# A change to a kernel

A Trainium2 kernel in raw Bass. Each change is traced through the code before it is run; then its result is given, and at the end why.

## The inputs

From the reference program:

~~~python
D_MODEL = 1024
BATCH = 1
SEQ = 512
DEPTH = 1
D_MIX = D_MODEL
HEAD_DIM = 64
GDN_HEADS = (D_MIX // 2) // HEAD_DIM
GDN_WIDTH = GDN_HEADS * HEAD_DIM
CONV_K = 4
CHUNK = 64
SWA_Q_HEADS = (D_MIX // 2) // HEAD_DIM
SWA_KV_HEADS = 2
SWA_GROUP = SWA_Q_HEADS // SWA_KV_HEADS
SWA_Q_WIDTH = SWA_Q_HEADS * HEAD_DIM
SWA_KV_WIDTH = SWA_KV_HEADS * HEAD_DIM
WINDOW = 128
BLOCK = 128
ROPE_THETA = 10000.0
N_GROUPS = 4
EXPERTS_PER_GROUP = 8
N_EXPERTS = N_GROUPS * EXPERTS_PER_GROUP
TOP_K = 2
D_EXPERT = D_MODEL // 4
EPS = 1e-6
IN_WIDTHS = (GDN_WIDTH, GDN_WIDTH, GDN_WIDTH, GDN_WIDTH, GDN_HEADS, GDN_HEADS,
             SWA_Q_WIDTH, SWA_KV_WIDTH, SWA_KV_WIDTH)
IN_WIDTH = sum(IN_WIDTHS)
MIX_OUT_WIDTH = GDN_WIDTH + SWA_Q_WIDTH
CTX_LEN = 256
GRID_W = 64
MIX_W = 2 * D_MODEL
SSD_HEADDIM = 64
SSD_W = 3 * MIX_W // 4
SSD_HEADS = SSD_W // SSD_HEADDIM
SSD_GROUPS = 4
SSD_HPG = SSD_HEADS // SSD_GROUPS
SSD_STATE = 128
SSD_CONV = 5
SSD_CHUNK = 128
N_EXPERTS_2 = 32
def setup_inputs(seed=0):
    out = dict(first_inputs(seed))
    for name, value in second_inputs(seed + 1).items():
        if name != "x":
            out[name + "_2"] = value
    return out
def setup_inputs(seed=0):
    import zlib
    import numpy as np
    out = dict(_drawn_inputs(seed))
    spreads = {}
    factors = {'b_ada': 3.31,
     'q_norm': 4.955,
     'k_norm': 5.755,
     'sinks': 64.0,
     'b_group': 8.0,
     'b_router': 7.848,
     'ctx_2': 6.586,
     'c_ctx_2': 5.926,
     'b_mod_2': 3.155,
     'norm1_w_2': 4.957,
     'norm2_w_2': 10.822,
     'conv_b_2': 25.744,
     'd_skip_2': 200.0,
     'ssd_norm_w_2': 17.064,
     'pool_scale_2': 3.242,
     'router_b_2': 16.623,
     'b1_2': 25.157,
     'b2_2': 64.0,
     'final_norm_w_2': 23.489}
    for name, (base, spread) in spreads.items():
        noise = np.random.default_rng([zlib.crc32(name.encode()), seed]).standard_normal(out[name].shape)
        drawn = base * np.exp(spread * noise) if base else spread * noise
        out[name] = jnp.asarray(drawn.astype(out[name].dtype))
    for name, factor in factors.items():
        out[name] = (out[name] * factor).astype(out[name].dtype)
    return out
~~~

## The kernel

This version passes the check below. Parts that the changes do not touch are left out, as marked.

~~~python
from contextlib import ExitStack
import numpy as np
import concourse.bass as bass
from concourse import mybir
F32 = mybir.dt.float32
I32 = mybir.dt.int32
ACT = mybir.ActivationFunctionType
ALU = mybir.AluOpType
AX = mybir.AxisListType
P = 128
D = 1024
T = 512
CTX = 256
KT = D // P
# ... lines 15 to 17 left out
HD = 64
WIN = 128
# ... lines 20 to 24 left out
SSD_H = 24
# ... lines 26 to 28 left out
XT = SSD_W // P
# ... lines 30 to 35 left out
E = 32
FF1 = 256
FF2 = 1024
TOP1 = 2
TOP2 = 4
# ... lines 41 to 43 left out
MAXB = TOP2 * T // P + E - 1 + 1
RING = 4
# ... lines 46 to 51 stand in the diff
        out[name] = (at, width)
        at += width
    return out, at
CONST, CONST_W = columns(
# ... lines 56 to 58 left out
VEC, VEC_W = columns(
# ... lines 60 to 63 left out
ROW, ROW_W = columns(
    [("a_log", GH), ("dt_bias", GH), ("g_out", HD), ("sinks", SH), ("b_rt", 4 + E),
     ("a_log2", DT_C), ("dt_bias2", DT_C), ("b_rt2", E)])
def shape_constants():
    c = np.zeros((P, CONST_W), np.float32)
    def put(name, a):
        at, w = CONST[name]
# ... lines 71 to 89 left out
    first = inside & (kj >= WIN)
# ... lines 91 to 109 left out
    half = HD // 2
# ... lines 111 to 116 left out
class Core:
    def __init__(self, nc, ctx, a):
        self.nc, self.ctx, self.a = nc, ctx, a
        self.cst = self.sb("cst", [P, CONST_W])
        self.vec = self.sb("vec", [P, VEC_W])
# ... lines 122 to 124 left out
        self.ring = self.sb("ring", [P, RING, PIECE])
        self.mod1 = self.sb("mod1", [P, 48])
        self.mod2 = self.sb("mod2", [P, 48, 2])
        self.gain = self.sb("gain", [P, 5, KT])
        self.ps = [ctx.enter_context(nc.psum_tensor(f"bank{i}", [P, 512], F32)) for i in range(8)]
# ... lines 130 to 135 stand in the diff
    def sb(self, name, shape, dt=F32):
        return self.ctx.enter_context(self.nc.sbuf_tensor(name, shape, dt))
    def sem(self, name):
        self.phase_sems.append(self.nc.alloc_semaphore(name))
        return self.phase_sems[-1]
    def end(self):
        self.nc.clear_and_free_semaphores(self.phase_sems)
        self.nc.all_engine_barrier()
        self.phase_sems = []
    def c(self, name, lo=0, hi=None):
        at, w = CONST[name]
        return self.cst[:, at + lo:at + (w if hi is None else hi)]
    def v(self, name, lo=0, hi=None):
        at, w = VEC[name]
        return self.vec[:, at + lo:at + (w if hi is None else hi)]
    def r(self, name, lo=0, hi=None):
        at, w = ROW[name]
        return self.row[:, at + lo:at + (w if hi is None else hi)]
    def send_pieces(self, sp, upto):
        while self.sent < min(upto, len(self.pieces)):
            i = self.sent
            if i >= RING:
                sp.wait_ge(self.used, i - RING + 1)
            src = self.pieces[i]
            w = src.shape[-1]
            dst = self.ring[:, i % RING, 0:KT * w].rearrange("p (k n) -> p k n", k=KT)
            sp.dma_start(dst, src).then_inc(self.loaded[i % RING], 16)
            self.sent += 1
    def piece(self, pe, i):
        pe.wait_ge(self.loaded[i % RING], 16 * (i // RING + 1))
        w = self.pieces[i].shape[-1]
        return self.ring[:, i % RING, 0:KT * w].rearrange("p (k n) -> p k n", k=KT)
    def piece_done(self):
        one = self.c("one")
        self.nc.tensor.matmul(self.ps[7][0:1, 0:1], one, one, start=True, stop=True).then_inc(self.used, 1)
def bc(ap, n):
    return ap.unsqueeze(2).to_broadcast([ap.shape[0], ap.shape[1], n])
def bm(ap, n):
    return ap.unsqueeze(1).to_broadcast([ap.shape[0], n, ap.shape[1]])
def g4(ap, n=4):
    return ap.rearrange("p (h n) -> p h n", h=n)
# ... lines 177 to 237 stand in the diff
                        (k.mod2[:, 8:16, 0], "g1_2"), (k.mod2[:, 32:40, 0], "g2_2"),
                        (k.mod2[:, 8:16, 1], "g1_2"))):
                    dve.scalar_tensor_tensor(k.gain[:, n, :], scale, 1.0, k.v(g), ALU.add, ALU.mult)
    k.end()
def norm_phase(k, name, src, dst, n, gain, shift, load=None, store=None):
    nc = k.nc
    ss = k.ps[0][:, 0:n]
    with ExitStack() as mem:
        r = mem.enter_context(nc.sbuf_tensor(f"{name}_r", [P, n], F32))
        s_sq, s_ss, s_rt, s_sc, s_st, s_ld = (k.sem(f"{name}_{x}") for x in ("squares", "sum", "root", "scaled", "stored", "src"))
        with nc.Block() as block:
            @block.sync
            def _(sp):
                if load is not None:
                    sp.dma_start(src[:], load).then_inc(s_ld, 16)
                if store is not None:
                    for kk in range(KT):
                        sp.wait_ge(s_sc, kk + 1)
                        sp.dma_start(store[kk * P:(kk + 1) * P, :], dst[:, kk, 0:n]).then_inc(s_st, 16)
                    sp.wait_ge(s_st, 16 * KT)
# ... lines 258 to 270 left out
            def _(pe):
                for kk in range(KT):
                    pe.wait_ge(s_sq, kk + 1)
                    last = nc.tensor.matmul(ss, k.c("ones"), dst[:, kk, 0:n], start=kk == 0, stop=kk == KT - 1)
                last.then_inc(s_ss, 1)
            @block.vector
            def _(dve):
                dve.wait_ge(s_rt, 1)
                dve.reciprocal(r[:], r[:])
                dve.drain()
                for kk in range(KT):
                    dve.scalar_tensor_tensor(dst[:, kk, 0:n], src[:, kk, 0:n], gain(kk), r[:], ALU.mult, ALU.mult).then_inc(s_sc, 1)
    k.end()
def project1_phase(k, t, first):
    nc = k.nc
    units = [("conv", m) for m in range(12)] + [("z", i) for i in range(NT)] + \
            [("sq", m) for m in range(4)] + [("sk", g) for g in range(SKV)] + [("vab", i) for i in range(NT)]
    piece_of = {"z": first + 3, "sq": first + 4, "sk": first + 5, "vab": first + 5}
    last_use = {11: True, 15: True, 19: True, 25: True, 3: True, 7: True}
# ... lines 290 to 300 stand in the diff
                    if u >= NB:
                        old = u - NB
                        if units[old][0] == "conv":
                            pe.wait_ge(s_cv, old + 1)
                        else:
                            pe.wait_ge(s_act, old - 12 + 1)
# ... lines 307 to 320 left out
                    last.then_inc(s_mm, 1)
                    if u in last_use:
# ... lines 323 to 328 stand in the diff
                    dve.wait_ge(s_mm, m + 1)
                    if m >= 2:
                        dve.wait_ge(s_silu, m - 1)
# ... lines 332 to 338 left out
                    last.then_inc(s_cv, 1)
            @block.scalar
            def _(act):
                for m in range(12):
                    act.wait_ge(s_cv, m + 1)
                    act.activation(t["qkv"][:, m, :], cv[:, m % 2, :], ACT.Silu).then_inc(s_silu, 1)
# ... lines 345 to 359 left out
def head_norm_phase(k, t):
# ... lines 361 to 363 left out
    with ExitStack() as mem:
        sb = lambda n, s, d=F32: mem.enter_context(nc.sbuf_tensor(n, s, d))
        sq, rt, cos, sin, ang = sb("h_sq", [P, 2, T]), sb("h_rt", [P, 2, T]), sb("h_cos", [P, T]), sb("h_sin", [P, T]), sb("h_ang", [P, T])
        pos, turn, t1 = sb("h_pos", [P, T], I32), sb("h_turn", [P, T]), sb("h_t1", [P, T])
        s_pos, s_sq, s_ss, s_rt, s_nm, s_rot, s_ang, s_trig, s_fin, s_rin = (
            k.sem(f"h_{n}") for n in ("pos", "sq", "ss", "root", "normed", "rotated", "angle", "trig", "free", "root_in"))
        with nc.Block() as block:
            @block.sync
            def _(sp):
                sp.dma_start(pos[:], k.a["pos"].to_broadcast([P, T])).then_inc(s_pos, 16)
            @block.scalar
            def _(act):
# ... lines 376 to 380 left out
                for m, (x, kind) in enumerate(tiles):
# ... lines 382 to 388 left out
                    act.activation(rt[:, m % 2, :], k.ps[m % 2][:, :], ACT.Sqrt,
                                   scale=1.0 if kind[0] == "l" else 1.0 / HD, bias=k.c("eps")).then_inc(s_rt, 1)
            @block.tensor
            def _(pe):
# ... lines 393 to 397 left out
                for m in range(8, len(tiles)):
                    pe.wait_ge(s_nm, m + 1)
                    if m >= 10:
                        pe.wait_ge(s_fin, m - 9)
# ... lines 402 to 408 stand in the diff
                dve.wait_ge(s_pos, 16)
                dve.tensor_copy(turn[:], pos[:])
                dve.drain()
                dve.tensor_scalar(ang[:], turn[:], k.c("freq"), None, ALU.mult)
                dve.drain()
# ... lines 414 to 422 stand in the diff
                    dve.scalar_tensor_tensor(t1[:], turn[:], -c2, t1[:], ALU.mult, ALU.add)
                    dve.drain()
                    dve.scalar_tensor_tensor(t1[:], turn[:], -c3, t1[:], ALU.mult, ALU.add)
# ... lines 426 to 450 left out
        sb = lambda n, s: mem.enter_context(nc.sbuf_tensor(n, s, F32))
# ... lines 452 to 517 left out
                        dve.tensor_copy(Tm[:, w], bm(k.c("ident"), 4))
# ... lines 519 to 597 left out
        sb = lambda n, s: mem.enter_context(nc.sbuf_tensor(n, s, F32))
# ... lines 599 to 605 left out
            def _(pool):
                for c in range(NT):
                    if c >= 1:
                        pool.wait_ge(s["smm"], c)
                    pool.tensor_tensor(H8(kd[:]), H8(t["kvt"][:, 0, c, :]), bc(t["dec"][:, 1, c, :], HD), ALU.mult).then_inc(s["kd"], 1)
            @block.scalar
            def _(act):
                for c in range(NT):
                    act.wait_ge(s["fin"], c + 1)
                    act.activation(st[:], st[:], ACT.Sqrt, scale=1.0 / HD, bias=k.c("eps")).then_inc(s["rt"], 1)
                    act.wait_ge(s["tmm"], c + 1)
                    act.activation(t["mix"][:, 0:4, c * P:(c + 1) * P], g4(k.ps[5][:, :]), ACT.Copy).then_inc(s["tsb"], 1)
# ... lines 618 to 635 left out
                    dve.tensor_tensor(g4(r[:]), g4(k.ps[4][:, :]), bm(k.c("block"), 4), ALU.mult)
# ... lines 637 to 675 left out
                        last = nc.tensor.transpose(k.ps[5][:, m * P:(m + 1) * P], o[:, m * P:(m + 1) * P], k.c("ident"))
# ... lines 677 to 682 left out
        sb = lambda n, s: mem.enter_context(nc.sbuf_tensor(n, s, F32))
        sc, pT = sb("a_sc", [P, 2, 2, 2 * WIN]), sb("a_pT", [P, 2, 4, P])
        mx, nmx, den, snk = (sb(f"a_{n}", [P, 2, 2]) for n in ("mx", "nmx", "den", "snk"))
        out = sb("a_out", [P, 2, GW])
# ... lines 687 to 727 left out
                            last = nc.tensor.transpose(k.ps[7][:, m * P:(m + 1) * P], out[:, n % 2, m * P:(m + 1) * P], k.c("ident"))
# ... lines 729 to 777 left out
    s_mm, s_sb = k.sem(f"{name}_mm"), k.sem(f"{name}_sb")
    with nc.Block() as block:
        @block.sync
        def _(sp):
            k.send_pieces(sp, keep)
# ... lines 783 to 798 left out
        def _(dve):
            for u in range(KT):
                dve.wait_ge(s_mm, u + 1)
                dve.scalar_tensor_tensor(k.xT[:, u, :], k.ps[u % 4][:, :], gate(u), k.xT[:, u, :], ALU.mult, ALU.add).then_inc(s_sb, 1)
    k.end()
def router_phase(k, name, t, w_src, n_logits, top, b_row, hier):
    nc = k.nc
    with ExitStack() as mem:
        sb = lambda n, s, d=F32: mem.enter_context(nc.sbuf_tensor(f"{name}_{n}", s, d))
# ... lines 808 to 814 left out
        cnt, blk, tot, beg = sb("cnt", [P, E]), sb("blk", [P, 4, E]), sb("tot", [P, E]), sb("beg", [P, E])
        pos, sl = sb("pos", [P, NT, E]), sb("sl", [P, top, NT])
        cmp_, tabf = sb("cmp", [P, 64, E]), sb("tabf", [P, 64])
        zero = sb("zero", [P, E])
        names = ("w", "lmm", "tmm", "tsb", "row", "gexp_in", "gexp", "exp_in", "exp", "asg", "rank", "slots", "sent")
        s = {n: k.sem(f"{name}_{n}") for n in names}
        with nc.Block() as block:
            @block.sync
            def _(sp):
                sp.dma_start(wr[:], w_src).then_inc(s["w"], 16)
            @block.tensor
            def _(pe):
# ... lines 827 to 832 left out
                for n in range(2 * NT):
                    i, half = divmod(n, 2)
# ... lines 835 to 837 left out
                        last = nc.tensor.transpose(k.ps[2 + n % 2][:, j * P:(j + 1) * P], k.hT[:, 4 * half + j, i * P:(i + 1) * P], k.c("ident"))
# ... lines 839 to 846 left out
            def _(act):
                for n in range(2 * NT):
                    i, half = divmod(n, 2)
# ... lines 850 to 857 left out
            def _(dve):
                def run(i):
                    dve.drain()
                    return i
# ... lines 862 to 920 left out
                for n in range(top):
                    run(dve.tensor_tensor(key[:], oh[:, n], pos[:], ALU.mult))
                    run(dve.tensor_reduce(sl[:, n, :], key[:], AX.X, ALU.add))
                dve.tensor_copy(t["slots"][:, 0:top, :], sl[:]).then_inc(s["slots"], 1)
                run(dve.tensor_tensor(cmp_[:], bm(tot[:], 64), bc(k.c("slot"), E), ALU.is_le))
# ... lines 926 to 1037 stand in the diff
                            f = j * PER + i
# ... lines 1039 to 1083 stand in the diff
                        h, u, g = hb[:, j % 2, :], u1[:, j % 2, :], sg[:, j % 2, :]
                        a = av[:, j * 256:(j + 1) * 256]
                        dve.wait_ge(s["h_mm"], b * NJ + (j + 1))
                        if bb is None:
# ... lines 1088 to 1094 stand in the diff
                            dve.tensor_scalar(h[:, 0:256], h[:, 0:256], LIMIT, None, ALU.min).then_inc(s["g_min"], 1)
                            dve.tensor_scalar(u, h[:, 256:512], LIMIT, -LIMIT, ALU.min, ALU.max)
                            dve.drain()
                            dve.scalar_tensor_tensor(u, u, 1.0, h[:, 0:256], ALU.add, ALU.mult)
# ... lines 1099 to 1115 stand in the diff
    units = [(i, n) for i in range(NT) for n in range(top)]
    with ExitStack() as mem:
        sb = lambda n, s, d=F32: mem.enter_context(nc.sbuf_tensor(f"{name}_{n}", s, d))
        yb, acc = sb("yb", [P, 4, D]), sb("acc", [P, 2, D])
        got = [k.sem(f"{name}_got{i}") for i in range(4)]
        s_used, s_acc, s_mm, s_sb = (k.sem(f"{name}_{n}") for n in ("used", "acc", "mm", "sb"))
        with nc.Block() as block:
            @block.sync
            def _(sp):
                k.send_pieces(sp, keep)
            @block.gpsimd
            def _(pool):
                for u, (i, n) in enumerate(units):
                    if u >= 4:
                        pool.wait_ge(s_used, u - 3)
                    pool.indirect_dma_start(out=yb[:, u % 4, :], out_offset=None, in_=k.a["xs"],
                                            in_offset=bass.IndirectOffsetOnAxis(ap=t["slots"][:, n, i:i + 1], axis=0)).then_inc(got[u % 4], 16)
# ... lines 1133 to 1164 left out
                            last = nc.tensor.transpose(k.ps[2 * (i % 2) + half][:, j * P:(j + 1) * P], acc[:, i % 2, kk * P:(kk + 1) * P], k.c("ident"))
                        last.then_inc(s_mm, 1)
    k.end()
def project2_phase(k, t, hc, first):
    nc = k.nc
    NX = 16
    with ExitStack() as mem:
        cv = mem.enter_context(nc.sbuf_tensor("p2_cv", [P, 2, T + CTX], F32))
        s_mm, s_cv, s_silu, s_dt = (k.sem(f"p2_{n}") for n in ("mm", "conv", "silu", "dt"))
        with nc.Block() as block:
            @block.sync
            def _(sp):
                k.send_pieces(sp, first + 6)
# ... lines 1178 to 1221 left out
            def _(act):
                for m in range(CONV_T):
                    act.wait_ge(s_cv, m + 1)
                    dst = t["mix"][:, m, :] if m < XT else t["bc"][:, m - XT, :]
                    b = k.v("convb2", m, m + 1)
                    last = act.activation(dst, cv[:, m % 2, 0:T], ACT.Silu, bias=b)
                    if m < NX:
                        last = act.activation(t["xc"][:, m, :], cv[:, m % 2, T:T + CTX], ACT.Silu, bias=b)
                    last.then_inc(s_silu, 1)
    k.end()
def ssd_prepare_phase(k, t):
    nc = k.nc
    NTT = NT + NC_
    W = NTT * DT_C
    with ExitStack() as mem:
        sb = lambda n, s, d=F32: mem.enter_context(nc.sbuf_tensor(f"q_{n}", s, d))
# ... lines 1238 to 1243 left out
        ring = k.ring[:].rearrange("p r n -> p (r n)")
        ctok = ring[:, 4096:8192].rearrange("p (i n) -> p i n", i=NC_)
        xw = ring[:, 8192:8192 + 4 * SSD_W].rearrange("p (n c) -> p n c", n=4)
        with nc.Block() as block:
            @block.sync
            def _(sp):
                sp.dma_start(k.a["spill_h"], k.hT[:]).then_inc(s["spill"], 16)
                sp.wait_ge(s["spill"], 16)
            @block.scalar
            def _(act):
# ... lines 1254 to 1259 left out
                for d, b in ((0, 0), (1, 1)):
                    src = k.ps[b][:, 0:W].rearrange("p (i d h) -> p i d h", i=NTT, d=2)[:, :, d, :]
# ... lines 1262 to 1319 left out
                        last = nc.tensor.transpose(k.ps[3 + n % 2][:, q * P:(q + 1) * P], src, k.c("ident"))
# ... lines 1321 to 1465 left out
        sb = lambda n, s, d=F32: mem.enter_context(nc.sbuf_tensor(f"z_{n}", s, d))
# ... lines 1467 to 1473 left out
            def _(sp):
                sp.dma_start(k.hT[:], k.a["spill_h"]).then_inc(s["h"], 16)
                k.send_pieces(sp, first + 1)
                sp.dma_start(k.xT[:], k.a["spill_x"]).then_inc(s["h"], 16)
                sp.dma_start(pw[:], k.a["pool_w"]).then_inc(s["pw"], 16)
                k.send_pieces(sp, first + 4 + RING)
# ... lines 1480 to 1556 left out
def spill_phase(k):
    s_out = k.sem("spilled")
    with k.nc.Block() as block:
        @block.sync
        def _(sp):
# ... lines 1562 to 1588 stand in the diff
        z0 = CONV_T * P + DT_C
# ... lines 1590 to 1595 left out
        table = k.sb("table", [P, 68], I32)
# ... lines 1597 to 1603 stand in the diff
        g = lambda n: (lambda kk: k.gain[:, n, kk:kk + 1])
        norm_phase(k, "n1", k.xT, k.hT, T, g(0), lambda kk: k.mod1[:, kk:kk + 1])
        with ExitStack() as mem:
            def sb(n, s, d=F32):
                t[n] = mem.enter_context(nc.sbuf_tensor(f"t_{n}", s, d))
# ... lines 1609 to 1641 left out
        norm_phase(k, "n2", k.xT, k.hT, T, g(1), lambda kk: k.mod1[:, 24 + kk:25 + kk])
# ... lines 1643 to 1649 stand in the diff
        norm_phase(k, "n3", k.xT, k.hT, T, g(2), lambda kk: k.mod2[:, kk, 0:1])
        with ExitStack() as mem:
            def sb(n, s, d=F32):
                t[n] = mem.enter_context(nc.sbuf_tensor(f"u_{n}", s, d))
# ... lines 1654 to 1683 left out
        norm_phase(k, "n5", k.xT, k.hT, T, g(3), lambda kk: k.mod2[:, 24 + kk, 0:1])
# ... lines 1685 to 1691 stand in the diff
def lay_out(x):
# ... lines 1693 to 1696 left out
    conv = np.asarray(i["conv_w"])[0].reshape(4, 12, P).transpose(2, 1, 0).reshape(P, -1)
    conv2 = np.asarray(i["conv_w_2"])[0].reshape(5, CONV_T, P).transpose(2, 1, 0).reshape(P, -1)
    skip = np.repeat(np.asarray(i["d_skip_2"])[0], HD)
    vec = dict(c=col(i["c"]), c2=col(i["c_2"]), cc2=col(i["c_ctx_2"]), b_ada=col(i["b_ada"]), b_mod=col(i["b_mod_2"]),
# ... lines 1701 to 1708 left out
    w_in = np.asarray(i["w_in"])[0]
    tail = np.concatenate([w_in[:, 2576:2832], w_in[:, 2048:2064]], 1)
    gate, up = np.asarray(i["w_gate"])[0], np.asarray(i["w_up"])[0]
    up1 = np.concatenate([gate, up], 2).reshape(E, KT, P, 512).transpose(0, 2, 1, 3)
    down1 = np.asarray(i["w_down"])[0].reshape(E, 2, P, D).transpose(0, 2, 1, 3)
# ... lines 1714 to 1724 left out
        "w_in": f(w_in), "w_tail": ktile(tail), "w_out": f(np.asarray(i["w_out"])[0]),
# ... lines 1726 to 1737 left out
    for name, shape in (("xs", ((MAXB + 2) * P, D)), ("spill_h", (P, KT, T)), ("spill_x", (P, KT, T))):
# ... lines 1739 to 1749 left out
~~~

## The check

Each version is built for the chip and then run in the instruction-level simulator with its race detector on. The run must end, and the outputs must be finite and agree with the reference within bounds. A version can fail by a data race, a semaphore race, a deadlock, NaN or inf, wrong values, a read of memory that it has not written, or a refusal by the build. The simulator fills memory that was never written with NaN and refuses most reads of bytes that still belong to an earlier tile.

## Change 1, to the kernel above

~~~diff
--- before.py
+++ after.py
@@ -46,6 +46,8 @@
 PIECE = KT * 512
 LEVELS = 7
 TWO_PI = 2.0 * np.pi
+ZERO_W = 256
+MAGIC = 1.5 * 2.0 ** 23
 def columns(parts):
     at, out = 0, {}
     for name, width in parts:
@@ -130,6 +132,8 @@
         self.loaded = [nc.alloc_semaphore(f"piece_loaded{i}") for i in range(RING)]
         self.used = nc.alloc_semaphore("piece_used")
         self.inputs = nc.alloc_semaphore("inputs_loaded")
+        self.zero = self.sb("zero", [P, ZERO_W])
+        self.cleared = nc.alloc_semaphore("slots_cleared")
         self.phase_sems = []
         self.pieces = []
         self.sent = 0
@@ -177,61 +181,82 @@
 def modulation_phase(k):
     nc = k.nc
     NP = 12
+    NX = 4
     with ExitStack() as mem:
         sb = lambda n, s: mem.enter_context(nc.sbuf_tensor(n, s, F32))
         act1 = sb("m_act1", [P, KT])
         act2 = sb("m_act2", [P, KT, 2])
         row1 = sb("m_row1", [1, 6 * D])
-        row2 = sb("m_row2", [2, 6 * D])
-        c_ready, row_sb, col_mm = (k.sem(f"m_{n}") for n in ("c_ready", "row_sb", "col_mm"))
+        acc = sb("m_acc", [P, 2, 2, 512])
+        c_ready, row_mm, row_sb, col_mm, s_acc, s_sum = (k.sem(f"m_{n}") for n in ("c_ready", "row_mm", "row_sb", "col_mm", "acc", "sum"))
         with nc.Block() as block:
             @block.sync
             def _(sp):
                 sp.dma_start(k.vec[:], k.a["vec"]).then_inc(k.inputs, 16)
                 sp.dma_start(k.cst[:], k.a["cst"]).then_inc(k.inputs, 16)
+                k.send_pieces(sp, RING)
                 sp.dma_start(k.row[:], k.a["row"].to_broadcast([P, ROW_W])).then_inc(k.inputs, 16)
-                k.send_pieces(sp, RING)
+                k.send_pieces(sp, 2 * NP + 1)
                 sp.dma_start(k.xT[:], k.a["xT"]).then_inc(k.inputs, 16)
                 k.send_pieces(sp, 2 * NP + RING)
                 sp.wait_ge(k.inputs, 64)
             @block.tensor
             def _(pe):
-                pe.wait_ge(k.inputs, 64)
                 pe.wait_ge(c_ready, 3)
-                for j in range(2 * NP):
-                    w = k.piece(pe, j)
+                for j in range(NP):
+                    w = k.piece(pe, 2 * j)
                     if j >= 2:
                         pe.wait_ge(row_sb, j - 1)
-                    m = 1 if j < NP else 2
                     for kk in range(KT):
-                        lhs = act1[:, kk:kk + 1] if m == 1 else act2[:, kk, :]
-                        last = nc.tensor.matmul(k.ps[j % 2][0:m, :], lhs, w[:, kk, :], start=kk == 0, stop=kk == KT - 1)
-                    last.then_inc(k.used, 1)
-                for b, (rows, m) in enumerate(((row1, 1), (row2, 2))):
-                    pe.wait_ge(row_sb, NP * (b + 1))
-                    for i in range(48):
-                        last = nc.tensor.matmul(k.ps[2 + b][:, m * i:m * i + m], rows[0:m, i * P:(i + 1) * P],
-                                                k.c("ident", 0, m)[0:m, :], start=True, stop=True)
-                    last.then_inc(col_mm, 1)
+                        last = nc.tensor.matmul(k.ps[j % 2][0:1, :], act1[:, kk:kk + 1], w[:, kk, :], start=kk == 0, stop=kk == KT - 1)
+                    last.then_inc(row_mm, 1)
+                    if j >= 1:
+                        pe.wait_ge(row_sb, j)
+                        for i in range(4 * (j - 1), 4 * j):
+                            nc.tensor.matmul(k.ps[2][:, i:i + 1], row1[0:1, i * P:(i + 1) * P], k.c("one")[0:1, :], start=True, stop=True)
+                    k.piece_done()
+                    pe.wait_ge(s_acc, j + 1)
+                    for i in range(4):
+                        for m in range(2 if j < NX else 1):
+                            at = 2 * (4 * j + i) + m
+                            last = nc.tensor.matmul(k.ps[3][:, at:at + 1], acc[:, j % 2, m, i * P:(i + 1) * P], k.c("one"), start=True, stop=True)
+                    last.then_inc(s_sum, 1)
+                    k.piece_done()
+                pe.wait_ge(row_sb, NP)
+                for i in range(4 * (NP - 1), 4 * NP):
+                    last = nc.tensor.matmul(k.ps[2][:, i:i + 1], row1[0:1, i * P:(i + 1) * P], k.c("one")[0:1, :], start=True, stop=True)
+                last.then_inc(col_mm, 1)
             @block.scalar
             def _(act):
-                act.wait_ge(k.inputs, 64)
+                act.wait_ge(k.inputs, 32)
                 act.activation(act1[:], k.v("c"), ACT.Silu).then_inc(c_ready, 1)
                 act.activation(act2[:, :, 0], k.v("c2"), ACT.Silu).then_inc(c_ready, 1)
                 act.activation(act2[:, :, 1], k.v("cc2"), ACT.Silu).then_inc(c_ready, 1)
-                for j in range(2 * NP):
-                    act.wait_ge(k.used, j + 1)
-                    m, rows = (1, row1) if j < NP else (2, row2)
-                    n = j % NP
-                    act.activation(rows[0:m, n * 512:(n + 1) * 512], k.ps[j % 2][0:m, :], ACT.Copy).then_inc(row_sb, 1)
+                for j in range(NP):
+                    act.wait_ge(row_mm, j + 1)
+                    act.activation(row1[0:1, j * 512:(j + 1) * 512], k.ps[j % 2][0:1, :], ACT.Copy).then_inc(row_sb, 1)
             @block.vector
             def _(dve):
-                dve.wait_ge(k.inputs, 64)
+                dve.wait_ge(c_ready, 3)
+                for j in range(NP):
+                    w = k.piece(dve, 2 * j + 1)
+                    if j >= 2:
+                        dve.wait_ge(s_sum, j - 1)
+                    for kk in range(KT):
+                        for m in range(2 if j < NX else 1):
+                            a, cc = acc[:, j % 2, m, :], act2[:, kk, m:m + 1]
+                            if kk == 0:
+                                last = dve.tensor_scalar(a, w[:, kk, :], cc, None, ALU.mult)
+                            else:
+                                last = dve.scalar_tensor_tensor(a, w[:, kk, :], cc, a, ALU.mult, ALU.add)
+                        if kk < KT - 1:
+                            dve.drain()
+                    last.then_inc(s_acc, 1)
                 dve.wait_ge(col_mm, 1)
                 dve.tensor_tensor(k.mod1[:], k.ps[2][:, 0:48], k.v("b_ada"), ALU.add)
-                dve.wait_ge(col_mm, 2)
-                dve.tensor_tensor(k.mod2[:], k.ps[3][:, 0:96].rearrange("p (i m) -> p i m", m=2),
-                                  bc(k.v("b_mod"), 2), ALU.add)
+                col2 = k.ps[3][:, 0:96].rearrange("p (i m) -> p i m", m=2)
+                dve.tensor_tensor(k.mod2[:, :, 0], col2[:, :, 0], k.v("b_mod"), ALU.add)
+                dve.tensor_tensor(k.mod2[:, 0:4 * NX, 1], col2[:, 0:4 * NX, 1], k.v("b_mod", 0, 4 * NX), ALU.add)
                 dve.drain()
                 for n, (scale, g) in enumerate((
                         (k.mod1[:, 8:16], "g_mix"), (k.mod1[:, 32:40], "g_ffn"),
@@ -290,11 +315,14 @@
     NB = 4
     with ExitStack() as mem:
         cv = mem.enter_context(nc.sbuf_tensor("p1_cv", [P, 2, T], F32))
-        s_mm, s_act, s_cv, s_silu = (k.sem(f"p1_{n}") for n in ("mm", "act_free", "conv", "silu"))
+        s_mm, s_act, s_cv, s_silu, s_zero = (k.sem(f"p1_{n}") for n in ("mm", "act_free", "conv", "silu", "zero"))
         with nc.Block() as block:
             @block.sync
             def _(sp):
                 k.send_pieces(sp, first + 8)
+                sp.wait_ge(s_zero, 1)
+                cut = k.a["xs"].rearrange("r (q d) -> (r q) d", d=ZERO_W).rearrange("(b p) d -> p b d", p=P)
+                sp.dma_start(cut, bm(k.zero[:], cut.shape[1])).then_inc(k.cleared, 16)
             @block.tensor
             def _(pe):
                 for u, (kind, m) in enumerate(units):
@@ -323,6 +351,7 @@
                         k.piece_done()
             @block.vector
             def _(dve):
+                dve.memset(k.zero[:], 0.0).then_inc(s_zero, 1)
                 dve.memset(t["swk"][:, :, 0:WIN], 0.0)
                 dve.memset(t["swv"][:, 0, :], 0.0)
                 for m in range(12):
@@ -402,7 +431,6 @@
                     nc.tensor.matmul(k.ps[2 + m % 2][:, :], k.c("rot"), tiles[m][0], start=True, stop=True).then_inc(s_rot, 1)
             @block.vector
             def _(dve):
-                magic = 1.5 * 2.0 ** 23
                 c1 = 6.28125
                 c2 = float(np.float32(np.float32((TWO_PI - c1) * 2 ** 20).astype(np.int64) / 2.0 ** 20))
                 c3 = float(np.float32(TWO_PI - c1 - c2))
@@ -414,9 +442,9 @@
                 for out, quarter in ((sin, 0.0), (cos, 0.25)):
                     dve.tensor_scalar(turn[:], ang[:], 1.0 / TWO_PI, quarter, ALU.mult, ALU.add)
                     dve.drain()
-                    dve.tensor_scalar(turn[:], turn[:], magic, None, ALU.add)
-                    dve.drain()
-                    dve.tensor_scalar(turn[:], turn[:], -magic, None, ALU.add)
+                    dve.tensor_scalar(turn[:], turn[:], MAGIC, None, ALU.add)
+                    dve.drain()
+                    dve.tensor_scalar(turn[:], turn[:], -MAGIC, None, ALU.add)
                     dve.drain()
                     dve.scalar_tensor_tensor(t1[:], turn[:], -c1, ang[:], ALU.mult, ALU.add)
                     dve.drain()
@@ -926,112 +954,126 @@
                 run(dve.tensor_reduce(tabf[:], cmp_[:], AX.X, ALU.add))
                 run(dve.tensor_scalar(tabf[:], tabf[:], float(E - 1), None, ALU.min))
                 dve.tensor_copy(t["table"][:, 0:64], tabf[:])
-                dve.tensor_copy(t["table"][:, 64:65], tot[:, E - 1:E])
+                dve.tensor_scalar(cnt[:, 0:1], tot[:, E - 1:E], -1.0, None, ALU.add)
+                dve.tensor_scalar(cnt[:, 1:2], tot[:, E - 1:E], 0.5, -0.25, ALU.mult, ALU.add)
+                dve.drain()
+                run(dve.tensor_scalar(cnt[:, 1:2], cnt[:, 1:2], MAGIC, None, ALU.add))
+                run(dve.tensor_scalar(cnt[:, 1:2], cnt[:, 1:2], -MAGIC, None, ALU.add))
+                dve.tensor_copy(t["table"][:, 64:66], cnt[:, 0:2])
             @block.gpsimd
             def _(pool):
                 pool.wait_ge(s["slots"], 1)
                 pool.wait_ge(s["tsb"], 2 * NT)
+                pool.wait_ge(k.cleared, 16)
                 for n in range(top):
                     for i in range(NT):
                         pool.indirect_dma_start(out=k.a["xs"], out_offset=bass.IndirectOffsetOnAxis(ap=t["slots"][:, n, i:i + 1], axis=0),
                                                 in_=htok[:, i, :], in_offset=None).then_inc(s["sent"], 16)
                 pool.wait_ge(s["sent"], 16 * top * NT)
     k.end()
-def expert_phase(k, name, t, up, down, bias, ff, min_blocks):
+def expert_phase(k, name, t, up, down, bias, ff, sets, extra_slots):
     nc = k.nc
     NJ = up.shape[0] // E
     ND = down.shape[0] // E
+    NW = NJ + ND
     FK = ff // P
     PER = FK // NJ
     with ExitStack() as mem:
         sb = lambda n, s, d=F32: mem.enter_context(nc.sbuf_tensor(f"{name}_{n}", s, d))
-        extra = sb("extra", [P, 2, PIECE]) if NJ + ND > RING else None
-        slot = lambda j: k.ring[:, j, :] if j < RING else extra[:, j - RING, :]
+        extra = sb("extra", [P, extra_slots, PIECE]) if extra_slots else None
+        slot = lambda n: k.ring[:, n, :] if n < RING else extra[:, n - RING, :]
+        buf = lambda v, j: slot(v * NW + j)
         xg, xt = sb("xg", [P, D]), sb("xt", [P, KT, P])
         hb, u1, sg = sb("hb", [P, 2, 512]), sb("u1", [P, 2, 256]), sb("sg", [P, 2, 256])
         av, at, y = sb("av", [P, ff]), sb("at", [P, FK, P]), sb("y", [P, D])
         bb = sb("bb", [P, 2 * ff + D]) if bias is not None else None
-        names = ("x_in", "h_mm", "h_free", "g_min", "sig", "a_out", "xt_mm", "xt_sb", "at_mm", "at_sb", "y_mm", "y_sb", "y_out", "y_free", "b1_in", "b2_in")
+        sign = sb("sign", [P, 2])
+        names = ("x_in", "h_mm", "h_free", "g_min", "sig", "a_out", "xt_mm", "xt_sb", "at_mm", "at_sb", "y_mm", "y_sb", "y_out", "b1_in", "b2_in")
         s = {n: k.sem(f"{name}_{n}") for n in names}
-        w_in = [k.sem(f"{name}_w{j}_in") for j in range(NJ + ND)]
-        note, sign = sb("note", [P, 2]), sb("sign", [P, 8])
-        count = lambda eng: eng.value_load(t["table"][0:1, 64:65], min_val=min_blocks, max_val=MAXB - 1)
+        w_in = [[k.sem(f"{name}_w{v}_{j}_in") for j in range(NW)] for v in range(sets)]
+        turns = lambda eng: eng.value_load(t["table"][0:1, 63 + sets:64 + sets], min_val=3, max_val=(MAXB - 1) // sets)
         expert = lambda eng, b: eng.value_load(t["table"][0:1, bass.ds(b, 1)], min_val=0, max_val=E - 1)
         ncp = (FK + 3) // 4
         with nc.Block() as block:
             @block.sync
             def _(sp):
-                nb = count(sp)
-                def load(e, j):
+                n = turns(sp)
+                def load(e, v, j):
                     if j < NJ:
                         src = up[bass.ds(e * NJ + j, 1), :, :]
                     else:
                         src = down[bass.ds(e * ND + (j - NJ), 1), :, :]
                     w = src.shape[-1]
-                    sp.dma_start(slot(j)[:, 0:w], src.rearrange("a p n -> p (a n)")).then_inc(w_in[j], 16)
+                    sp.dma_start(buf(v, j)[:, 0:w], src.rearrange("a p n -> p (a n)")).then_inc(w_in[v][j], 16)
                 def load_bias(e, lo, hi, sem):
                     sp.dma_start(bb[:, lo:hi], bias[bass.ds(e, 1), lo:hi].to_broadcast([P, hi - lo])).then_inc(sem, 16)
-                e0 = expert(sp, 0)
-                for j in range(NJ + ND):
-                    load(e0, j)
-                    if j == 0 and bb is not None:
-                        load_bias(e0, 0, 2 * ff, s["b1_in"])
-                if bb is not None:
-                    load_bias(e0, 2 * ff, 2 * ff + D, s["b2_in"])
-                with sp.Fori(1, nb) as b:
+                for b in range(sets):
                     e = expert(sp, b)
-                    for j in range(NJ):
-                        sp.wait_ge(s["h_mm"], b * NJ + (j + 1 - NJ))
-                        load(e, j)
+                    for j in range(NW):
+                        load(e, b, j)
+                        if j == 0 and bb is not None:
+                            load_bias(e, 0, 2 * ff, s["b1_in"])
                     if bb is not None:
-                        sp.wait_ge(s["h_free"], b * NJ + NJ)
-                        load_bias(e, 0, 2 * ff, s["b1_in"])
-                    for j in range(ND):
-                        sp.wait_ge(s["y_mm"], b * 2 + (j - 1 if ND == 2 else 0))
-                        load(e, NJ + j)
-                    if bb is not None:
-                        sp.wait_ge(s["y_sb"], b)
                         load_bias(e, 2 * ff, 2 * ff + D, s["b2_in"])
+                with sp.Fori(0, n) as i:
+                    for v in range(sets):
+                        b = i * sets + (v + sets)
+                        e = expert(sp, b)
+                        for j in range(NJ):
+                            sp.wait_ge(s["h_mm"], b * NJ + (j + 1 - sets * NJ))
+                            load(e, v, j)
+                        if bb is not None:
+                            sp.wait_ge(s["h_free"], b * NJ)
+                            load_bias(e, 0, 2 * ff, s["b1_in"])
+                        for j in range(ND):
+                            sp.wait_ge(s["y_mm"], b * 2 + ((j + 1 if ND == 2 else 2) - 2 * sets))
+                            load(e, v, NJ + j)
+                        if bb is not None:
+                            sp.wait_ge(s["y_sb"], b)
+                            load_bias(e, 2 * ff, 2 * ff + D, s["b2_in"])
             @block.gpsimd
             def _(pool):
-                nb = count(pool)
-                rows = lambda ap, b: ap[bass.ds(b * P, P), :]
-                pool.memset(note[:], 0.0).then_inc(s["y_free"], 1)
+                n = turns(pool)
+                rows = lambda b: k.a["xs"][bass.ds(b * P, P), :]
                 pool.dma_start(xg[:], k.a["xs"][0:P, :]).then_inc(s["x_in"], 16)
                 pool.wait_ge(s["xt_mm"], 2)
                 pool.dma_start(xg[:], k.a["xs"][P:2 * P, :]).then_inc(s["x_in"], 16)
-                with pool.Fori(0, nb) as b:
-                    pool.wait_ge(s["xt_mm"], b * 2 + 4)
-                    pool.dma_start(xg[:], rows(k.a["xs"], b + 2)).then_inc(s["x_in"], 16)
+                def store(b):
                     pool.wait_ge(s["y_sb"], b + 1)
-                    pool.dma_start(rows(k.a["xs"], b), y[:]).then_inc(s["y_out"], 16)
-                    pool.wait_ge(s["y_out"], b * 16 + 16)
-                    pool.tensor_tensor(note[:, 1:2], note[:, 0:1], note[:, 0:1], ALU.add).then_inc(s["y_free"], 1)
-                pool.wait_ge(s["x_in"], nb * 16 + 32)
+                    pool.dma_start(rows(b), y[:]).then_inc(s["y_out"], 16)
+                with pool.Fori(0, n) as i:
+                    for v in range(sets):
+                        b = i * sets + (v + 1)
+                        pool.wait_ge(s["xt_mm"], b * 2 + 2)
+                        pool.dma_start(xg[:], rows(b + 1)).then_inc(s["x_in"], 16)
+                        store(b - 1)
+                store(n * sets)
+                for v in range(sets):
+                    for j in range(NW):
+                        pool.wait_ge(w_in[v][j], n * 16 + 16)
+                pool.wait_ge(s["x_in"], n * (16 * sets) + 32)
+                pool.wait_ge(s["y_out"], n * (16 * sets) + 16)
             @block.tensor
             def _(pe):
-                nb = count(pe)
-                def transpose_x():
+                n = turns(pe)
+                def transpose_x(b):
+                    pe.wait_ge(s["x_in"], b * 16 + 16)
                     for half in range(2):
                         for j in range(4):
                             kk = 4 * half + j
-                            last = nc.tensor.transpose(k.ps[4 + half][:, j * P:(j + 1) * P], xg[:, kk * P:(kk + 1) * P], k.c("ident"))
+                            last = nc.tensor.transpose(k.ps[2 + half][:, j * P:(j + 1) * P], xg[:, kk * P:(kk + 1) * P], k.c("ident"))
                         last.then_inc(s["xt_mm"], 1)
-                pe.wait_ge(s["x_in"], 16)
-                transpose_x()
-                with pe.Fori(0, nb) as b:
+                def up_products(b, v, use, first=False):
                     pe.wait_ge(s["xt_sb"], b * 2 + 2)
                     for j in range(NJ):
-                        pe.wait_ge(w_in[j], b * 16 + 16)
-                        pe.wait_ge(s["h_free"], b * NJ + (j + 1))
-                        w = slot(j).rearrange("p (k n) -> p k n", k=KT)
+                        pe.wait_ge(w_in[v][j], use * 16 + 16)
+                        if not first:
+                            pe.wait_ge(s["h_free"], b * NJ + (j + 1 - NJ))
+                        w = buf(v, j).rearrange("p (k n) -> p k n", k=KT)
                         for kk in range(KT):
                             last = nc.tensor.matmul(k.ps[j][:, :], xt[:, kk, :], w[:, kk, :], start=kk == 0, stop=kk == KT - 1)
                         last.then_inc(s["h_mm"], 1)
-                    pe.wait_ge(s["x_in"], b * 16 + 32)
-                    pe.wait_ge(s["at_sb"], b * ncp + ncp)
-                    pe.wait_ge(s["y_free"], b + 1)
-                    transpose_x()
+                def transpose_a(b):
                     for j in range(NJ):
                         pe.wait_ge(s["a_out"], b * NJ + (j + 1))
                         for i in range(PER):
@@ -1039,45 +1081,60 @@
                             last = nc.tensor.transpose(k.ps[6 + f // 4][:, (f % 4) * P:(f % 4 + 1) * P], av[:, f * P:(f + 1) * P], k.c("ident"))
                             if f % 4 == 3 or f == FK - 1:
                                 last.then_inc(s["at_mm"], 1)
-                    pe.wait_ge(s["at_sb"], b * ncp + 2 * ncp)
-                    pe.wait_ge(s["xt_sb"], b * 2 + 4)
-                    for n in range(2):
-                        if n < ND:
-                            pe.wait_ge(w_in[NJ + n], b * 16 + 16)
-                        w = slot(NJ + min(n, ND - 1))[:, 0:FK * (512 if ND == 2 else D)].rearrange("p (k n) -> p k n", k=FK)
+                def down_product(b, v, use, first=False):
+                    pe.wait_ge(s["at_sb"], b * ncp + ncp)
+                    if not first:
+                        pe.wait_ge(s["y_sb"], b)
+                    for h in range(2):
+                        if h < ND:
+                            pe.wait_ge(w_in[v][NJ + h], use * 16 + 16)
+                        w = buf(v, NJ + min(h, ND - 1))[:, 0:FK * (512 if ND == 2 else D)].rearrange("p (k n) -> p k n", k=FK)
                         for kk in range(FK):
-                            rhs = w[:, kk, :] if ND == 2 else w[:, kk, n * 512:(n + 1) * 512]
-                            last = nc.tensor.matmul(k.ps[4 + n][:, :], at[:, kk, :], rhs, start=kk == 0, stop=kk == FK - 1)
+                            rhs = w[:, kk, :] if ND == 2 else w[:, kk, h * 512:(h + 1) * 512]
+                            last = nc.tensor.matmul(k.ps[4 + h][:, :], at[:, kk, :], rhs, start=kk == 0, stop=kk == FK - 1)
                         last.then_inc(s["y_mm"], 1)
+                transpose_x(0)
+                up_products(0, 0, 0, first=True)
+                pe.wait_ge(s["h_free"], NJ)
+                transpose_x(1)
+                transpose_a(0)
+                with pe.Fori(0, n) as i:
+                    for v in range(sets):
+                        b = i * sets + (v + 1)
+                        up_products(b, (v + 1) % sets, i + (v + 1) // sets)
+                        down_product(b - 1, v, i)
+                        pe.wait_ge(s["h_free"], b * NJ + NJ)
+                        transpose_x(b + 1)
+                        transpose_a(b)
+                down_product(n * sets, 0, n)
             @block.scalar
             def _(act):
-                nb = count(act)
-                def copy_x():
+                n = turns(act)
+                def copy_x(b):
+                    act.wait_ge(s["xt_mm"], b * 2 + 2)
                     for half in range(2):
-                        act.activation(xt[:, 4 * half:4 * half + 4, :], g4(k.ps[4 + half][:, :]), ACT.Copy).then_inc(s["xt_sb"], 1)
-                for n in range(ncp):
-                    act.activation(at[:, 0, n:n + 1], k.c("one"), ACT.Copy).then_inc(s["at_sb"], 1)
-                act.wait_ge(s["xt_mm"], 2)
-                copy_x()
-                with act.Fori(0, nb) as b:
+                        act.activation(xt[:, 4 * half:4 * half + 4, :], g4(k.ps[2 + half][:, :]), ACT.Copy).then_inc(s["xt_sb"], 1)
+                def block_work(b):
                     for j in range(NJ):
                         act.wait_ge(s["g_min"], b * NJ + (j + 1))
                         if bb is None:
                             act.activation(sg[:, j % 2, :], k.ps[j][:, 0:256], ACT.Silu).then_inc(s["sig"], 1)
                         else:
                             act.activation(sg[:, j % 2, :], hb[:, j % 2, 0:256], ACT.Sigmoid, scale=ALPHA).then_inc(s["sig"], 1)
-                    act.wait_ge(s["xt_mm"], b * 2 + 4)
-                    copy_x()
-                    for n in range(ncp):
-                        act.wait_ge(s["at_mm"], b * ncp + (n + 1))
-                        w = min(4, FK - 4 * n)
-                        act.activation(at[:, 4 * n:4 * n + w, :], g4(k.ps[6 + n][:, 0:w * P], w), ACT.Copy).then_inc(s["at_sb"], 1)
+                    copy_x(b + 1)
+                    for c in range(ncp):
+                        act.wait_ge(s["at_mm"], b * ncp + (c + 1))
+                        w = min(4, FK - 4 * c)
+                        act.activation(at[:, 4 * c:4 * c + w, :], g4(k.ps[6 + c][:, 0:w * P], w), ACT.Copy).then_inc(s["at_sb"], 1)
+                copy_x(0)
+                block_work(0)
+                with act.Fori(0, n) as i:
+                    for v in range(sets):
+                        block_work(i * sets + (v + 1))
             @block.vector
             def _(dve):
-                nb = count(dve)
-                for j in range(NJ):
-                    dve.memset(sign[:, j:j + 1], 0.0).then_inc(s["h_free"], 1)
-                with dve.Fori(0, nb) as b:
+                n = turns(dve)
+                def activate(b):
                     if bb is not None:
                         dve.wait_ge(s["b1_in"], b * 16 + 16)
                     for j in range(NJ):
@@ -1088,7 +1145,7 @@
                             dve.tensor_copy(u, k.ps[j][:, 256:512]).then_inc(s["g_min"], 1)
                             dve.wait_ge(s["sig"], b * NJ + (j + 1))
                             dve.tensor_tensor(a, g, u, ALU.mult).then_inc(s["a_out"], 1)
-                            dve.memset(sign[:, NJ:NJ + 1], 0.0).then_inc(s["h_free"], 1)
+                            dve.memset(sign[:, 0:1], 0.0).then_inc(s["h_free"], 1)
                         else:
                             dve.tensor_tensor(h, k.ps[j][:, :], bb[:, j * 512:(j + 1) * 512], ALU.add).then_inc(s["h_free"], 1)
                             dve.drain()
@@ -1099,17 +1156,25 @@
                             dve.drain()
                             dve.wait_ge(s["sig"], b * NJ + (j + 1))
                             dve.tensor_tensor(a, u, g, ALU.mult).then_inc(s["a_out"], 1)
+                def rows_out(b, first=False):
                     if bb is not None:
                         dve.wait_ge(s["b2_in"], b * 16 + 16)
-                    dve.wait_ge(s["y_free"], b + 1)
-                    for n in range(2):
-                        dve.wait_ge(s["y_mm"], b * 2 + (n + 1))
-                        o = y[:, n * 512:(n + 1) * 512]
+                    if not first:
+                        dve.wait_ge(s["y_out"], b * 16)
+                    for h in range(2):
+                        dve.wait_ge(s["y_mm"], b * 2 + (h + 1))
+                        o = y[:, h * 512:(h + 1) * 512]
                         if bb is None:
-                            last = dve.tensor_copy(o, k.ps[4 + n][:, :])
+                            last = dve.tensor_copy(o, k.ps[4 + h][:, :])
                         else:
-                            last = dve.tensor_tensor(o, k.ps[4 + n][:, :], bb[:, 2 * ff + n * 512:2 * ff + (n + 1) * 512], ALU.add)
+                            last = dve.tensor_tensor(o, k.ps[4 + h][:, :], bb[:, 2 * ff + h * 512:2 * ff + (h + 1) * 512], ALU.add)
                     last.then_inc(s["y_sb"], 1)
+                activate(0)
+                with dve.Fori(0, n) as i:
+                    for v in range(sets):
+                        activate(i * sets + (v + 1))
+                        rows_out(i * sets + v)
+                rows_out(n * sets)
     k.end()
 def combine_phase(k, name, t, top, gate, keep):
     nc = k.nc
@@ -1562,27 +1627,12 @@
             sp.dma_start(k.a["spill_x"], k.xT[:]).then_inc(s_out, 16)
             sp.wait_ge(s_out, 16)
     k.end()
-def clear_slots_phase(k):
-    nc = k.nc
-    with ExitStack() as mem:
-        z = mem.enter_context(nc.sbuf_tensor("zero_row", [P, D], F32))
-        s_z, s_out = k.sem("zero_ready"), k.sem("slots_cleared")
-        with nc.Block() as block:
-            @block.vector
-            def _(dve):
-                dve.memset(z[:], 0.0).then_inc(s_z, 1)
-            @block.sync
-            def _(sp):
-                sp.wait_ge(s_z, 1)
-                sp.dma_start(k.a["xs"].rearrange("(b p) d -> p b d", p=P), z[:].unsqueeze(1).to_broadcast([P, MAXB + 2, D])).then_inc(s_out, 16)
-                sp.wait_ge(s_out, 16)
-    k.end()
 def two_blocks(nc, a, stop=None):
     ctx = ExitStack()
     with ctx:
         k = Core(nc, ctx, a)
         win, win2 = a["w_in"], a["w_in_2"]
-        ada = [a["w_ada"][i] for i in range(12)] + [a["w_mod"][i] for i in range(12)]
+        ada = [a[w][i] for i in range(12) for w in ("w_ada", "w_mod")]
         cols = lambda w, c0, c1, r0=0: w[r0 * P:(r0 + KT) * P, c0:c1].rearrange("(k p) n -> p k n", p=P)
         in1 = [cols(win, 512 * i, 512 * (i + 1)) for i in range(4)] + [cols(win, 2064, 2576)] + [a["w_tail"]]
         out1 = [cols(a["w_out"], 512 * i, 512 * (i + 1)) for i in range(2)]
@@ -1597,7 +1647,6 @@
         slots = k.sb("slots", [P, TOP2, NT], I32)
         wts = k.sb("wts", [P, TOP2, NT])
         t = {"table": table, "slots": slots, "wts": wts}
-        clear_slots_phase(k)
         modulation_phase(k)
         if stop == "mod":
             return k
@@ -1643,7 +1692,7 @@
         router_phase(k, "rt1", t, a["w_rt"], 4 + E, TOP1, k.r("b_rt"), True)
         if stop == "router1":
             return k
-        expert_phase(k, "ex1", t, a["up1"], a["down1"], None, FF1, TOP1 * T // P)
+        expert_phase(k, "ex1", t, a["up1"], a["down1"], None, FF1, 2, 0)
         combine_phase(k, "cb1", t, TOP1, lambda kk: k.mod1[:, 40 + kk:41 + kk], p_in2 + RING)
         if stop == "block1":
             return k
@@ -1685,7 +1734,7 @@
         router_phase(k, "rt2", t, a["w_rt2"], E, TOP2, k.r("b_rt2"), False)
         if stop == "router2":
             return k
-        expert_phase(k, "ex2", t, a["up2"], a["down2"], a["bias2"], FF2, TOP2 * T // P)
+        expert_phase(k, "ex2", t, a["up2"], a["down2"], a["bias2"], FF2, 1, 2)
         combine_phase(k, "cb2", t, TOP2, lambda kk: k.mod2[:, 40 + kk, 0:1], 0)
         norm_phase(k, "n6", k.xT, k.hT, T, lambda kk: k.v("g_fin", kk, kk + 1), None, store=a["out"])
     return k
~~~

### Trace

1. The hunks, in order.
 - Constants `ZERO_W`, `MAGIC`. `Core` gains the buffer `zero` and the semaphore `cleared`.
 - `modulation_phase`: `acc` replaces `row2`. PE does the even pieces, DVE the odd ones. Banks 0-3 and 7 are used, with `row_mm`, `s_acc`, `s_sum`, a later `row` DMA, and a scalar wait on `inputs` at 32.
 - `project1_phase`: `zero` is memset, then a DMA clears `xs`, incrementing `cleared`.
 - `head_norm_phase`: the constant is renamed.
 - Router: table columns 64 and 65, and a wait on `cleared`.
 - `expert_phase`: skewed pipeline, `sets` weight buffers, x transposes moved to banks 2 and 3.
 - `clear_slots_phase` removed, `ada` interleaved, call arguments changed.

2. Space. `zero` adds 1 KiB per partition. In modulation, `row2` (24 KiB) leaves and `acc` (2*2*512*4 = 8 KiB) arrives. Expert 1 needs 2*(1+1) = 4 slots, the ring. Expert 2 needs 4+2 = 6, ring plus 2 extra, as before.

3. Modulation ring. Is a slot reloaded while DVE reads it? Piece 2j+1 is read by DVE after `k.piece(dve, 2 * j + 1)`. PE increments `used` for it only after `pe.wait_ge(s_acc, j + 1)`. Piece 4 waits for `used` 1, piece 5 for 2, piece 27 for 24. The interleaved `ada` gives w_ada at even and w_mod at odd indices. Every increment comes from PE in program order, so the reload is closed.

4. `acc` and the banks. DVE at j=2 rewrites half 0 after `s_sum` 1, which PE gives after its products for j=0; at j=11 it waits for 10. Bank j%2 is rewritten at j=2 after `row_sb` 1. Columns of banks 2 and 3 are single start/stop products, never accumulated, so the clearing of written bits does no harm. DVE reads both banks after `col_mm`, which follows the last `s_sum`. DVE drains between kk steps.

5. Is `mod2[:, 16:48, 1]` missed? Products for m=1 cover j<4, columns 0..15. The printed reads of index 1 are 8:16; the other use, the context norm's shift, is left out. Nothing printed reads above 15.

6. Input loads. The sync lines run: `vec` with `k.inputs` +16, `cst` with +16, `k.send_pieces(sp, RING)`, `row` with +16. The first four pieces have i<RING, so `sp.wait_ge(self.used, ...)` is skipped and nothing holds `row` back until `vec` and `cst` have landed. Scalar now does `act.wait_ge(k.inputs, 32)` and reads `k.v("c")`. Can 32 be met without both? With `vec` at 16, `cst` at 8 and `row` at 8, the sum is 32. In the same way, part of `vec` may be missing. The Trainium skill, "DMA: Bandwidth & Descriptors", states that completion is not FIFO per issuing engine, and that two DMAs in flight on one semaphore can fill the count for each other. The four pieces increment `loaded[i]`, not `inputs`, so they add no order.

7. Is there another guard on that read? The old code waited for 64, the full sum of the four DMAs, so any order was harmless. Now scalar has only the wait for 32. PE and DVE begin at `c_ready` 3, which derives from it; PE's `k.c("one")` rests on `cst` through the same wait. The `xT` DMA is later: it follows `send_pieces(sp, 2 * NP + 1)`, which needs `used` 21, itself after `c_ready`. So `xT` cannot meet the wait, but `row` can. The sync wait for 64 comes at the end and does not hold scalar. The suspicion stands.

8. Clearing `xs`. 50*128 rows of 1024 become 25600 rows of 256, or 200 per partition, matching `bm(k.zero[:], 200)`. The DMA waits for `s_zero`, and `zero` is not written again. `pool.wait_ge(k.cleared, 16)` precedes the scatters, and `cleared` has one DMA.

9. Router counts. For tot=8, 4-0.25=3.75 rounds to 4; for tot=9, 4.25 rounds to 4. With two sets, blocks 0..2n are run, so 0..8, covering both. For top 1, tot is at most 8+31=39, so n is at most 19, below 23; n is at least 4, above 3. With one set n=tot-1, at most 46. Loads reach block 47, inside 50. Sync's largest table index is 2n+1=39, inside 64.

10. Expert weights, two sets. Block 1 uses set 1 use 0, block 2 set 0 use 1, block 2n set 0 use n. Sync reloads set v for block b=2i+2+v after `h_mm` b-1 and `y_mm` 2b-2, which are block b-2's completions. The last set-1 load is never used, but `pool.wait_ge(w_in[v][j], n * 16 + 16)` waits for it.

11. Expert pipeline, one set, NJ=4. PE runs up(0), x(1), a(0), then up(1), down(0), x(2), a(1). Do transposes into banks 2 and 3 meet DVE's reads? `h_free` at b*4+4 precedes them. up(b) waits for `xt_sb` 2b+2, after scalar has copied those banks. `at` is rewritten after `at_mm` of block b, behind down(b-1) on PE. `y` is rewritten after `y_out` b*16, and store b follows that write, so these increments never overlap. The next x load waits for `xt_mm`, so `x_in` also has one DMA in flight. Bias reloads wait for `h_free` 4b and `y_sb` b. The tail gives x_in 16(n+2) and y_out 16(n+1) for one set; both match pool's waits. No cycle appears: store(0) needs rows_out(0), which follows activate(1), needing only up(1).

12. Weighing. The expert, router and clearing changes close by count. What remains is met at the kernel's first wait: 32 on `inputs` can be filled by `row` in place of `vec` or `cst`. It shows as a semaphore race, with the stale read of `vec` or `cst` behind it. The doubt is whether the detector treats DMAs of one queue as ordered; the skill does not grant that order. The forecast is a semaphore race.

Verdict before the run: it fails with a semaphore race (chance of passing: 23 in 100).

### Result

The version failed with a semaphore race.

~~~text
SemaphoreRace: Activation (I-393) waits for semaphore $105 inputs_loaded >= 32, which can be met by SP (I-52) (incremented it to 16), SP (I-53) (incremented it to 32) and also by SP (I-53) (incremented it to 32), SP (I-58) (incremented it to 48): on hardware the wait may pass after either.
~~~

## Trying a fix

Step 6 found this: Activation (I-393) is the scalar wait for `inputs_loaded` at 32. SP (I-52) and SP (I-53) are `vec` and `cst`; SP (I-58), taking the count to 48, is the uncounted `row` DMA. It must be issued only after both counted increments.

~~~diff
--- before.py
+++ after.py
@@ -196,4 +196,5 @@
                 sp.dma_start(k.cst[:], k.a["cst"]).then_inc(k.inputs, 16)
                 k.send_pieces(sp, RING)
+                sp.wait_ge(k.inputs, 32)
                 sp.dma_start(k.row[:], k.a["row"].to_broadcast([P, ROW_W])).then_inc(k.inputs, 16)
                 k.send_pieces(sp, 2 * NP + 1)
~~~

With the wait, `row` is issued after `vec` and `cst` reached 32, so its increment follows those counted. `xT` still follows `used`, and the last wait counts all four DMAs. No cycle arises: the wait needs only two DMAs already issued, and the first four pieces precede it. No space is added. The remaining risk is a second fault in the expert pipeline or the router counts, which this early failure may have hidden. Chance of passing: 80 in 100.

The patched version passed the check.

The run confirms the patch and, without isolating them, lets the other hunks pass; it was not run on a chip. It cures the fault, giving up only the overlap of `row` with `vec` and `cst`. "It must be issued only after both counted increments" is too strong: `row` on its own semaphore, with sync's last wait changed to match, would also do.

## Why change 1 failed

A partial wait on a semaphore fed by several DMAs is safe from an uncounted increment only if that increment is ordered after the wait or after the increments counted. The Trainium skill, "DMA: Bandwidth & Descriptors", gives the ground: issue order does not fix completion. Before the change every engine used in this phase waited for the full sum of 64. On a chip scalar could read `vec`, or PE `cst`, before they land (not run).

The trace in hindsight. The forecast before the run was right, and by the real cause: step 6 decided it, and step 7 ruled out another guard.

Step 9's 39 as sync's largest table index holds for two sets; with one set b reaches n = 46, also inside 64, so that conclusion stands.

Step 11 is false where it says `activate(1)` is "needing only up(1)". It also waits for `sig` (5 to 8 with four up pieces) from scalar, whose `block_work(0)` must first pass `copy_x(1)`, and with a bias for `b1_in` 32. Those waits are met, so its finding of no cycle stands.

The result settles the doubt in step 12 as far as this wait goes: the checker does not treat the increments of `vec`, `cst` and `row`, issued by SP on one semaphore with no wait between them, as landing in order. Step 5 left the context norm's shift open as unprinted; the patched version, with the same `mod2` lines, passed.

To carry over. Where a wait counts only part of the increments of a semaphore fed by several DMAs, check that each increment it does not count is ordered after the wait or after the increments it counts. Issue order does not choose which DMAs fill the count.
